# A change to a kernel

A Trainium2 kernel in raw Bass. Each change is traced through the code before it is run; then its result is given, and at the end why.

## The inputs

From the reference program:

~~~python
D_MODEL = 1024
BATCH = 1
SEQ = 256
DEPTH = 2
N_MIXERS = 2
N_MOBA = (DEPTH + 1) // 2
N_GDN = DEPTH // 2
MOBA_HEAD_DIM = 128
MOBA_HEADS = D_MODEL // MOBA_HEAD_DIM
MOBA_WIDTH = MOBA_HEADS * MOBA_HEAD_DIM
MOBA_BLOCK = 256
MOBA_TOP_K = 3
MOBA_Q_CHUNK = 64
MOBA_IN = 4 * MOBA_WIDTH
GDN_HEAD_DIM = 128
GDN_HEADS = D_MODEL // GDN_HEAD_DIM
GDN_WIDTH = GDN_HEADS * GDN_HEAD_DIM
GDN_CONV = 4
GDN_CHUNK = 64
GDN_IN = 4 * GDN_WIDTH + 2 * GDN_HEADS
DEEPNORM_ALPHA = (2.0 * DEPTH) ** 0.25
DEEPNORM_BETA = (8.0 * DEPTH) ** -0.25
LN_EPS = 1e-5
RMS_EPS = 1e-6
L2_EPS = 1e-6
ADA_INIT_SCALE = 0.1
NEG = -1e30
DEPTH_2 = 1
F32 = jnp.float32
EPS = 1e-6
MEM_LEN = 256
GRID_W = 64
CONV_W = 3
ML_HEADS = 4
ML_HEAD_DIM = 128
ML_WIDTH = ML_HEADS * ML_HEAD_DIM
ML_CHUNK = 64
NA_HEADS = 8
NA_HEAD_DIM = 64
NA_WIDTH = NA_HEADS * NA_HEAD_DIM
NA_WIN_ROWS_MAX = 8
NA_WIN_COLS = 16
XA_HEADS = 4
XA_HEAD_DIM = 128
XA_WIDTH = XA_HEADS * XA_HEAD_DIM
N_BRANCHES = 3
D_FF = 2816
def setup_inputs(seed=0):
    out = dict(first_inputs(seed))
    for name, value in second_inputs(seed + 1).items():
        if name != "x":
            out[name + "_2"] = value
    return out
def setup_inputs(seed=0):
    import zlib
    import numpy as np
    out = dict(_drawn_inputs(seed))
    spreads = {}
    factors = {'ln_g': 3.083,
     'gdn_norm_w': 25.836,
     'b_ml_igate_2': 64.0,
     'b_ml_conv_2': 21.582,
     'ml_norm_g_2': 19.131,
     'na_rpb_2': 28.637,
     'mem_norm_g_2': 8.0,
     'b_merge_gate_2': 8.0,
     'b_ffn_conv_2': 20.674,
     'ln_b': 4.091,
     'ffn_norm_g_2': 5.72}
    for name, (base, spread) in spreads.items():
        noise = np.random.default_rng([zlib.crc32(name.encode()), seed]).standard_normal(out[name].shape)
        drawn = base * np.exp(spread * noise) if base else spread * noise
        out[name] = __import__('jax').numpy.asarray(drawn.astype(out[name].dtype))
    for name, factor in factors.items():
        out[name] = (out[name] * factor).astype(out[name].dtype)
    return out
~~~

## The kernel

This version passes the check below. Parts that the changes do not touch are left out, as marked.

~~~python
from contextlib import ExitStack
import numpy as np
import concourse.bass as bass
from concourse import mybir
F32 = mybir.dt.float32
F32R = mybir.dt.float32r
ALU = mybir.AluOpType
ACT = mybir.ActivationFunctionType
X = mybir.AxisListType.X
P = 128
D = 1024
KT = D // P
S = 256
NEG = -1e30
DEPTH = 2
ALPHA = (2.0 * DEPTH) ** 0.25
LN_EPS = 1e-5
EPS = 1e-6
FF = 2816
FT = FF // P
UNIT = 8
GROUP = 4
PAIR = 2
RAW = 4
ADA = 48
LEVELS = 7
STAGES = [("moba_in", 32), ("moba_out", 8), ("gdn_in", 32), ("gdn_out", 8),
          ("mem_kv", 8), ("w_in", 32), ("merge", 24), ("branch", 12), ("w_out", 8), ("ffn_up", 44),
          ("ffn_down", FT)]
FIRST = {}
_n = 0
for _name, _count in STAGES:
    FIRST[_name] = _n
    _n += _count
# ... lines 35 to 43 stand in the diff
COUNT = dict(STAGES)
# ... lines 45 to 52 stand in the diff
          ("merge_b", 24), ("ffn_norm", 8), ("ffn_conv", 66), ("ffn_conv_b", 22),
          ("a_log", 1), ("dt_bias", 1), ("b_ig", 1), ("b_fg", 1)]
PCOL = {}
# ... lines 56 to 62 left out
CCOL = {}
# ... lines 64 to 68 left out
ML_ROWS = 36
def build(nc, io):
    ctx = ExitStack()
    with ctx:
        _program(nc, io, ctx)
def _program(nc, io, ctx):
# ... lines 75 to 81 stand in the diff
        ("_centred", "_scaled", "_x"): [("ln0", KT), ("ln1", KT)],
# ... lines 83 to 90 left out
    for kinds, order in turns.items():
        for kind in kinds:
            at = 0
# ... lines 94 to 97 left out
    def sem(name):
        name = shared.get(name, name)
        if name not in sems:
            sems[name] = ctx.enter_context(nc.semaphore(name))
        return sems[name]
    def after(name, n):
        return sem(name), n + start.get(name, 0)
# ... lines 105 to 107 left out
    in_hi = sb("in_hi", [P, FT, S], F32R)
    in_lo = sb("in_lo", [P, FT, S], F32R)
    x_t = sb("x_t", [P, KT, S])
    proj = sb("proj", [P, 32, S])
# ... lines 112 to 115 left out
    cs = sb("cs", [P, KT])
    mod = sb("mod", [P, 2, 24])
    stat = sb("stat", [P, 2, S])
    ln_bias = sb("ln_bias", [P, 2, KT])
    rows = sb("rows", [ML_ROWS, 6, S])
# ... lines 121 to 123 left out
    small = sb("small", [P, 2, 16])
    work = sb("work", [P, 5 * 1024])
    memkv = sb("memkv", [P, 8, S])
    mem_vnat = sb("mem_vnat", [P, 2, 4 * P])
    ps = ctx.enter_context(nc.psum_tensor("ps", [P, 8, 512], F32))
    def area(at, *shape, of=work):
        v = of[:, at:at + int(np.prod(shape))]
# ... lines 131 to 141 stand in the diff
    fbuf = [area(2048 + 512 * u, 2, S) for u in range(2)]
    eb = [area(2048, 4, S), area(1024, 4, S)]
    ml_vnat = area(0, 2, 4 * P)
    wsum = area(3584, 2, S)
# ... lines 146 to 160 left out
    y_nat = proj[:, 0:KT, :].rearrange("p (t a) b -> p t (a b)", t=2)
# ... lines 162 to 165 left out
    ones = consts[:, CCOL["fw"]:CCOL["fw"] + P]
# ... lines 167 to 169 left out
    def param(name, k=0, n=1, rows_=P):
        return params[0:rows_, PCOL[name] + k:PCOL[name] + k + n]
# ... lines 172 to 174 left out
    def half(bank, k):
        return ps[:, bank, k * S:(k + 1) * S]
    def flat(t):
        return t.rearrange("p a b -> p (a b)")
    loaded, hi_done, lo_done, unit_done, taken = (sem(n) for n in
        ("pair_loaded", "unit_hi", "unit_lo", "unit_multiplied", "bank_taken"))
    def all_taken(name, n=None):
        return GROUP + FIRST[name] + (COUNT[name] if n is None else n)
    block = ctx.enter_context(nc.Block())
    @block.sync
    def _(sp):
        sp.dma_start(params[:], io["params"]).then_inc(sem("params_in"), 16)
        def load(g, src, i=None):
            at = 0 if i is None else i
            if i is not None or g >= RAW:
                sp.wait_ge(lo_done, at * RAW * PAIR + PAIR * (g - RAW + 1))
            sp.dma_start(raw[:, g % RAW, :], src).then_inc(sem(f"slot_in{g % RAW}"), 16)
            if i is not None or g >= 2:
                sp.wait_ge(sem(f"slot_in{(g - 2) % RAW}"), at * 16 + 16 * ((g - 2) // RAW + 1))
                sp.sem_inc(loaded, 1)
# ... lines 195 to 203 left out
        for g in range(2):
            load(g, io["moba_first"][g])
        load(2, io["ada_first"][0])
        sp.dma_start(x_t[:], io["x_t"]).then_inc(sem("x_in"), 16)
        for g in range(3, 10):
# ... lines 209 to 215 stand in the diff
            if start == 0:
                sp.dma_start(consts[:], io["consts"]).then_inc(sem("consts_in"), 16)
# ... lines 218 to 234 stand in the diff
            load_stage(name, head, (pairs - head) // RAW * RAW)
            done = head + (pairs - head) // RAW * RAW
            load_stage(name, done, pairs - done)
        for g in (137, 138):
            sp.wait_ge(sem(f"slot_in{g % RAW}"), 16 * (g // RAW + 1))
            sp.sem_inc(loaded, 1)
# ... lines 241 to 246 left out
    def _(pe):
# ... lines 248 to 300 left out
        def keep_warm(n, bank):
            for _ in range(n):
                pe.matmul(half(bank, 0), ident, consts[:, 0:S], start=True, stop=True)
        def sum_tiles(out, src, ready, name, tiles=KT):
            for k in range(tiles):
                pe.wait_ge(*after(ready, k + 1))
                mm = pe.matmul(out, ones, src[:, k, :], start=(k == 0), stop=(k == tiles - 1))
            mm.then_inc(sem(name), 1)
        def transposes(src, tiles, banks, name, per_bank=2):
# ... lines 310 to 359 left out
        def add_partitions(chunks, name):
            for c in chunks:
                for n in range(KT):
                    mm = pe.matmul(ps[:, 7, c * KT + n:c * KT + n + 1], acc[:, c, n * P:(n + 1) * P], ones[:, 0:1],
                                   start=True, stop=True)
            mm.then_inc(sem(name), 1)
# ... lines 366 to 396 left out
        for p in range(KT):
            ada_products(p)
            if p == 1:
                pe.wait_ge(lo_done, 3)
# ... lines 401 to 404 left out
        pe.wait_ge(lo_done, 4)
        unit(3)
# ... lines 407 to 414 stand in the diff
            for c in range(2):
                mm = pe.transpose(ps[:, bank, c * P:(c + 1) * P], proj[:, 24 + t, c * P:(c + 1) * P], ident)
# ... lines 417 to 432 left out
        high_tile("in1", 7, base=8)
# ... lines 434 to 449 stand in the diff
            mm = pe.matmul(ps[0:40, 6, 0:S], gdn_wg[:, k, :], h_t[:, k, :], start=(k == 0), stop=(k == KT - 1))
        mm.then_inc(sem("gdn_gates"), 1)
        project("gdn_in", None, first_group=1, groups=5)
# ... lines 453 to 471 left out
        for n in range(8):
            u = n % GROUP
            pe.wait_ge(lo_done, LOADED["gdn_in"] + 24 + n + 1)
            pe.wait_ge(taken, FIRST["gdn_in"] + 24 + n + 1)
# ... lines 476 to 483 stand in the diff
        pe.wait_ge(*after("gdn_silu", 6))
        pe.wait_ge(taken, all_taken("gdn_in"))
        for sg in range(2):
# ... lines 487 to 575 left out
            for q, c, p, j, t0, t1 in each():
# ... lines 577 to 580 left out
                if q % 2:
# ... lines 582 to 594 stand in the diff
        first_units("w_in", "in5")
        for k in range(KT):
            mm = pe.matmul(ps[0:64 + ML_ROWS, 6, 0:S], ml_wg[:, k, :], h_t[:, k, :], start=(k == 0), stop=(k == KT - 1))
        mm.then_inc(sem("ml_gates"), 1)
        project("w_in", None, first_group=1, groups=3)
        pe.wait_ge(taken, all_taken("w_in", 16))
# ... lines 601 to 650 left out
        pe.wait_ge(taken, all_taken("w_in", 28))
        transposes(proj[:, 24:28, :], 4, (4, 5), "na_v")
        pe.wait_ge(*after("ml_hsq", 4))
        for h in range(4):
# ... lines 655 to 661 stand in the diff
        attention("na", 8, lambda h: proj[64 * (h % 2):64 * (h % 2) + 64, 16 + h // 2, :],
# ... lines 663 to 665 left out
        pe.wait_ge(taken, all_taken("w_in"))
# ... lines 667 to 682 left out
        def seed(n):
            pe.wait_ge(taken, all_taken("w_out", n + 1))
            for t in range(2):
                pe.matmul(ps[:, 4 + 2 * t + n // 4, (n % 4) * P:(n % 4 + 1) * P], x_t[:, n, t * P:(t + 1) * P], ident,
# ... lines 687 to 696 stand in the diff
        def down(k, t):
# ... lines 698 to 718 left out
    def _(act):
        act_in = [0]
        def link(ins):
            act_in[0] += 1
            ins.then_inc(sem("act_chain"), 1)
            act.wait_ge(*after("act_chain", act_in[0]))
# ... lines 725 to 734 left out
        def high(name, n):
            if FIRST[name] + n >= GROUP:
                act.wait_ge(unit_done, FIRST[name] + n - GROUP + 1)
            high_part(place(name, n), n % GROUP)
# ... lines 739 to 746 left out
        def plain(dst):
            def evac(i, u):
                act.copy(dst[:, bass.ds(i * GROUP + u, 1), :], ps[:, u:u + 1, 0:S]).then_inc(taken, 1)
            return evac
        def split(tag, tiles, src, ready, ready_at, base=0):
            for k in range(tiles):
# ... lines 753 to 770 stand in the diff
        act.wait_ge(*after("params_in", 16))
        act.activation(cs[:], param("c", 0, 8), ACT.Silu).then_inc(sem("cs_ready"), 1)
        act.wait_ge(*after("cs_ready", 1))
        for n in range(GROUP):
            high("moba_in", n)
        for k in range(KT):
            act.wait_ge(sem("ada_rows"), k + 1)
            if k >= 2:
# ... lines 779 to 785 stand in the diff
            act.copy(dst, half(n % GROUP, 0)).then_inc(taken, 1)
# ... lines 787 to 795 left out
        def attention(name, heads, finish, beside=None, round_next=None):
            for h in range(heads + 1):
                if h < heads:
                    act.wait_ge(*after(f"{name}_max", h + 1))
                    for qt in range(2):
                        act.activation(lg[name][h % 2][:, qt, :], lg[name][h % 2][:, qt, :], ACT.Exp,
                                       bias=small[:, 0, 4 * (h % 2) + qt:4 * (h % 2) + qt + 1],
# ... lines 803 to 840 left out
        def moba_finish(h):
            act.wait_ge(*after("moba_out", h + 1))
            act.copy(in_hi[:, 8 + h, :], gated[h % 2]).then_inc(sem("in1_hi"), 1)
# ... lines 844 to 846 left out
        for n in range(KT):
            high("moba_out", n + GROUP)
        squares("ln0", x_t, "ln0_centred")
        root("ln0", LN_EPS)
# ... lines 851 to 857 stand in the diff
                act.copy(in_hi[:, k - 1, :], h_t[:, k - 1, :]).then_inc(sem("in2_hi"), 1)
        def evac_conv(i, u):
            act.wait_ge(*after("conv_free", i * GROUP + (u + 1)))
            act.copy(cin[u][:, 3:3 + S], ps[:, u, 0:S])
            act.activation(proj[:, bass.ds(i * GROUP + u, 1), :], ps[:, u:u + 1, 0:S], ACT.Copy,
                           scale=params[:, bass.ds(i * GROUP + (PCOL["gdn_conv"] + 72 + u), 1)]).then_inc(taken, 1)
        act.wait_ge(*after("ln0_x", KT))
        project("gdn_in", evac_conv, groups=1)
        act.activation(gexp[0:8, 2, 0:1], param("a_log", 0, 1, 8), ACT.Exp).then_inc(sem("gdn_a"), 1)
        act.wait_ge(*after("gdn_gates", 1))
        act.activation(rows[0:8, 3, :], ps[32:40, 6, 0:S], ACT.Sigmoid).then_inc(sem("gdn_rows"), 1)
        act.wait_ge(*after("gdn_z", 1))
        link(act.activation(rows[0:8, 1, :], rows[0:8, 0, :], ACT.Abs))
        link(act.activation(rows[0:8, 1, :], rows[0:8, 1, :], ACT.Exp, scale=-1.0))
        act.activation(rows[0:8, 1, :], rows[0:8, 1, :], ACT.Ln, bias=1.0).then_inc(sem("gdn_ln"), 1)
        project("gdn_in", evac_conv, first_group=1, groups=5)
# ... lines 874 to 888 stand in the diff
        act.copy(gcol[:].rearrange("p a b c -> p (a b c)"), ps[:, 6, 0:32]).then_inc(sem("gdn_col_done"), 1)
        act.wait_ge(*after("gdn_col_done", 1))
        act.activation(gexp[:, 1, :], gcol[:, 0, 1, :], ACT.Exp).then_inc(sem("gdn_e1"), 1)
        for sg in range(2):
# ... lines 893 to 929 left out
            for q in range(2):
# ... lines 931 to 938 stand in the diff
        for n in range(KT):
            high("gdn_out", n + GROUP)
            if n == 3:
                root("mem", EPS)
            if n in (4, 5):
                for k in range(4 * (n - 4), 4 * (n - 3)):
                    act.wait_ge(*after("mem_h", k + 1))
                    act.copy(in_hi[:, 8 + k, :], h_t[:, k, :]).then_inc(sem("in4_hi"), 1)
# ... lines 947 to 991 left out
        for h in range(4):
# ... lines 993 to 999 left out
            act.copy(flat(pt["ml"]), ps[:, 7, :]).then_inc(sem("ml_pt"), 1)
            if h < 3:
                stream("w_in", 22 + 3 * h, proj[:, 22 + 3 * h, :])
            act.wait_ge(*after("ml_pv", h + 1))
# ... lines 1004 to 1011 stand in the diff
            act.wait_ge(*after(f"{name}_pv", h + 1))
            p0 = rows_ * (h % 2) if rows_ == 64 else 0
            t = h // 2 if rows_ == 64 else h
            act.copy(in_hi[p0:p0 + rows_, base + t, :], ps[p0:p0 + rows_, 7, 0:S]).then_inc(sem(f"{name}_high"), 1)
        def gate(n):
            act.wait_ge(unit_done, FIRST["merge"] + n + 1)
            act.activation(proj[:, n, :], half(n % GROUP, 0), ACT.Identity, bias=param("merge_b", n)).then_inc(taken, 1)
# ... lines 1019 to 1025 left out
        act.wait_ge(taken, all_taken("merge"))
        for b in range(3):
            act.activation(proj[:, 8 * b:8 * b + 8, :], proj[:, 8 * b:8 * b + 8, :], ACT.Sigmoid).then_inc(sem("gates"), 1)
        act.wait_ge(taken, all_taken("merge"))
        for n in range(COUNT["branch"]):
            high("branch", n + GROUP)
        split("in7", KT, lambda k: h_t[:, k, :], "merged", lambda k: 9 + k // 2)
        root_table()
        for n in range(KT):
            high("w_out", n + GROUP)
            act.wait_ge(taken, all_taken("w_out", n + 1))
            square("ffn", x_t, n)
        root("ffn", EPS, (3, 1))
        split("in8", KT, lambda k: h_t[:, k, :], "ffn_h", lambda k: k + 1)
        def ffn(i, base):
            first = FIRST["ffn_up"] + GROUP * base
            for m in range(2):
                act.wait_ge(unit_done, i * GROUP + (first + 2 * m + 1))
                act.wait_ge(*after("ffn_pair_free", i * 2 + (2 * base + m + 1)))
                act.copy(cin[m][:, 1:1 + S], ps[:, 2 * m, 0:S]).then_inc(taken, 1)
                act.wait_ge(unit_done, i * GROUP + (first + 2 * m + 2))
                act.copy(fbuf[m][:, 1, :], ps[:, 2 * m + 1, 0:S]).then_inc(taken, 1)
# ... lines 1048 to 1054 left out
                act.activation(fbuf[m][:, 0, :], fbuf[m][:, 0, :], ACT.Gelu_apprx_tanh,
                               bias=params[:, bass.ds(i * 2 + (PCOL["ffn_conv_b"] + 2 * base + m), 1)]
# ... lines 1057 to 1069 left out
        for t in range(2):
            act.wait_ge(sem("down_done"), t + 1)
            for c in range(2):
                if c:
                    act.wait_ge(sem("final_gained"), 2 * t + 1)
# ... lines 1075 to 1085 stand in the diff
        count = [0]
        def link(ins):
            count[0] += 1
            ins.then_inc(sem("dve_chain"), 1)
            dve.wait_ge(*after("dve_chain", count[0]))
        def unit_at(r, i=None, stride=0):
            c = slice((r % PAIR) * UNIT * P, (r % PAIR + 1) * UNIT * P)
            if i is None:
                return raw[:, (r // PAIR) % RAW, c]
            slot = (i * (stride // PAIR) + r // PAIR) % RAW
            return raw[:, bass.ds(slot, 1), c].rearrange("p a b -> p (a b)")
        def low_part(src, u):
            dve.tensor_tensor(w_lo[:, u, :], src, w_hi[:, u, :].bitcast(F32), ALU.subtract).then_inc(lo_done, 1)
        def low(name, n):
            dve.wait_ge(hi_done, FIRST[name] + n + 1)
            low_part(unit_at(place(name, n)), n % GROUP)
# ... lines 1102 to 1104 left out
        def project(name, before=None, first_group=0, groups=None):
# ... lines 1106 to 1111 left out
        def split(tag, tiles, src, base=0):
# ... lines 1113 to 1116 left out
        def h_tile(k):
            return h_t[:, k, :]
# ... lines 1119 to 1132 left out
        def modulation(at, chunks, column, one_plus=None):
            link(dve.tensor_tensor(flat_mod[:, KT * at:KT * (at + chunks)], ps[:, 7, column:column + KT * chunks],
                                   param("ada_b", KT * at, KT * chunks), ALU.add))
            if one_plus is not None:
                scale = flat_mod[:, one_plus * KT:one_plus * KT + KT]
                link(dve.tensor_scalar(scale, scale, 1.0, None, ALU.add))
        pair_of = lambda v: v.rearrange("p (a b) -> p a b", a=2)
        for k in range(KT):
            dve.wait_ge(sem("ada_columns"), k + 1)
            dve.tensor_tensor(pair_of(mod[:, 0, 0:2 * KT])[:, :, k:k + 1], pair_of(ps[:, 6 + k % 2, 0:2]),
                              pair_of(param("ada_b", 0, 2 * KT))[:, :, k:k + 1], ALU.add).then_inc(sem("mod_tile"), 1)
            dve.wait_ge(sem("mod_tile"), k + 1)
# ... lines 1145 to 1156 stand in the diff
                r = MIXED + 2 * u + 1
                dve.wait_ge(loaded, i * (8 // PAIR) + (r // PAIR + 1))
                dve.wait_ge(lo_done, i * 8 + r)
# ... lines 1160 to 1171 stand in the diff
                    dve.wait_ge(*after(f"{name}_scores", h + 1))
# ... lines 1173 to 1180 left out
                if h < heads:
# ... lines 1182 to 1184 left out
                    for qt in range(2):
                        ins = dve.tensor_scalar(lg[name][h % 2][:, qt, :], lg[name][h % 2][:, qt, :], a[:, qt:qt + 1], None, ALU.mult)
# ... lines 1187 to 1197 left out
        def moba_logits(h):
            for qt in range(2):
                ins = dve.scalar_tensor_tensor(lg["moba"][h % 2][:, qt, :], half(4 + h % 2, qt), float(P) ** -0.5,
                                               strip("neg", qt), ALU.mult, ALU.add)
            ins.then_inc(sem("moba_logits"), 1)
        def moba_finish(h):
# ... lines 1204 to 1206 left out
            dve.tensor_tensor(gated[h % 2], half(7, 0), proj[:, 16 + h, :], ALU.mult).then_inc(sem("moba_out"), 1)
            dve.wait_ge(*after("in1_hi", h + 1))
            dve.tensor_tensor(in_lo[:, 8 + h, :], gated[h % 2], in_hi[:, 8 + h, :].bitcast(F32), ALU.subtract
                              ).then_inc(sem("in1_lo"), 1)
# ... lines 1211 to 1227 stand in the diff
            y = half(n % GROUP, 0)
            dve.wait_ge(unit_done, FIRST[name] + (n if unit is None else unit) + 1)
            if gate is None:
                dve.tensor_tensor(x_t[:, n, :], x_t[:, n, :], y, ALU.add).then_inc(taken, 1)
            else:
                dve.scalar_tensor_tensor(x_t[:, n, :], y, gate, x_t[:, n, :], ALU.mult, ALU.add).then_inc(taken, 1)
        def centre(tag):
            dve.wait_ge(*after(f"{tag}_sum", 1))
            for k in range(KT):
                dve.scalar_tensor_tensor(x_t[:, k, :], half(4, 0), -1.0 / D, x_t[:, k, :], ALU.mult, ALU.add
# ... lines 1238 to 1244 stand in the diff
        def low_input(tag, k, src, base=0):
# ... lines 1246 to 1270 stand in the diff
            dve.memset(cin[m][:, 0:3], 0.0).then_inc(sem("edges"), 1)
        def conv(i, u):
            first = FIRST["gdn_in"]
            dve.wait_ge(taken, i * GROUP + (GROUP + first + u + 1))
            tile = proj[:, bass.ds(i * GROUP + u, 1), :]
            for n, tap in enumerate((2, 1, 0)):
                if n:
                    dve.wait_ge(*after("conv_tap", i * 8 + (2 * u + n)))
                ins = dve.scalar_tensor_tensor(tile, cin[u][:, tap:tap + S].rearrange("p (a b) -> p a b", a=1),
# ... lines 1280 to 1291 left out
        for c in range(2):
            ins = dve.tensor_tensor_scan(rows[0:8, 2, c * P:(c + 1) * P], rows[0:8, 4, c * P:(c + 1) * P],
                                         rows[0:8, 0, c * P:(c + 1) * P], 0.0, ALU.add, ALU.add)
        ins.then_inc(sem("gdn_rows"), 1)
        project("gdn_in", conv, first_group=1, groups=5)
        def unit_length(t):
            two = proj[:, 2 * t:2 * t + 2, :]
            dve.wait_ge(*after("gdn_unit_bc", t + 1))
# ... lines 1300 to 1316 stand in the diff
        dve.tensor_tensor(gexp[:, 1, :], gexp[:, 1, :], gcol[:, 1, 1, :], ALU.mult).then_inc(sem("gdn_e1"), 1)
        dve.wait_ge(*after("gdn_unit", 8))
        one = ident.rearrange("p (a b) -> p a b", a=1).to_broadcast([P, 4, P])
        for sg in range(2):
            for p in range(2):
# ... lines 1322 to 1327 left out
                for m in range(2):
# ... lines 1329 to 1332 left out
                    for c in range(2):
                        ins = dve.tensor_scalar(dec[:, 2 * m + c, :], ps[:, m, c * P:(c + 1) * P],
# ... lines 1335 to 1346 left out
            for lv in range(LEVELS):
                for p in range(2):
                    n = (sg * LEVELS + lv) * 2 + p
                    t, tt = tri(8, 2 * sg + p), tri(16, 2 * sg + p)
                    if lv == 0:
                        dve.wait_ge(*after("gdn_p", n + 1))
                        dve.tensor_tensor(t, one, ps[:, 6 + p, :].rearrange("p (a b) -> p a b", a=4), ALU.subtract)
                        dve.tensor_tensor(tt, one, ctm[p], ALU.subtract).then_inc(sem("gdn_t"), 1)
# ... lines 1355 to 1359 left out
                    dve.tensor_tensor(tt, tt, ps[:, 2 * p + 1, :].rearrange("p (a b) -> p a b", a=4), ALU.subtract
                                      ).then_inc(sem("gdn_t"), 1)
            dve.wait_ge(*after("gdn_s1", sg + 1))
# ... lines 1363 to 1368 stand in the diff
                dve.wait_ge(*after("gdn_osq", t + 1))
                src = two
            else:
                dve.wait_ge(*after("gdn_osq", t + 1))
# ... lines 1373 to 1380 stand in the diff
                two = proj[:, 2 * t:2 * t + 2, :]
# ... lines 1382 to 1461 left out
        for h in range(4):
# ... lines 1463 to 1473 left out
            for d in range(2):
                r = h + 32 * d
                ins = dve.tensor_tensor(den[:, 2 * d:2 * d + 2].rearrange("p (a b) -> p a b", b=1),
# ... lines 1477 to 1482 left out
            for qt in range(2):
                ins = dve.tensor_scalar(wsum[:, qt, :], e[:, qt, :], den[:, qt:qt + 1], None, ALU.mult)
            link(ins)
            for qt in range(2):
                dve.scalar_tensor_tensor(wsum[:, qt, :], e[:, 2 + qt, :], den[:, 2 + qt:3 + qt], wsum[:, qt, :],
                                         ALU.mult, ALU.add).then_inc(sem("ml_w"), 1)
            for n in range(3 if h < 3 else 2):
                low("w_in", 20 + 3 * h + n + GROUP)
            dve.wait_ge(*after("ml_o", 1))
# ... lines 1492 to 1499 stand in the diff
            dve.wait_ge(*after("ml_rms_bc", t + 1))
# ... lines 1501 to 1504 left out
        def na_logits(h):
            dve.wait_ge(*after("na_bias", h + 1))
            dve.scalar_tensor_tensor(flat(lg["na"][h % 2]), ps[:, 4 + h % 2, :], 64.0 ** -0.5, flat(bias[h % 2]),
                                     ALU.mult, ALU.add).then_inc(sem("na_logits"), 1)
# ... lines 1509 to 1584 left out
        for t in range(2):
# ... lines 1586 to 1589 left out
            dve.tensor_tensor(y_nat[:, t, 0:512], ps[:, 4 + 2 * t, :], gain[:, 0:512], ALU.mult
                              ).then_inc(sem("final_gained"), 1)
# ... lines 1592 to 1612 stand in the diff
                else:
                    pool.wait_ge(*after(f"{tag}_total", k - 1))
                    ins = pool.tensor_tensor(stat[:, 0, :], stat[:, 0, :], src[:, k, :], ALU.add)
                ins.then_inc(sem(f"{tag}_total"), 1)
# ... lines 1617 to 1619 left out
        for sg in range(2):
            for p in range(2):
                g = 2 * sg + p
                for m in range(2):
                    pool.wait_ge(*after("gdn_qe", 2 * g + m + 1))
                    ins = pool.tensor_tensor(qg[:, 2 * p + m, :], qg[:, 2 * p + m, :], proj[:, 2 * g + m, P:S], ALU.mult)
# ... lines 1626 to 1680 left out
    return np.ascontiguousarray(np.hstack([out[n] for n, _ in CONSTS]).astype(np.float32))
# ... lines 1682 to 1687 left out
def _paired(units):
    return np.ascontiguousarray(units.reshape(-1, PAIR, P, UNIT * P).transpose(0, 2, 1, 3).reshape(-1, P, PAIR * UNIT * P))
# ... lines 1690 to 1701 left out
def kernel(**inputs):
# ... lines 1703 to 1709 left out
    moba_in = _rows_of(_by_output(np.concatenate([moba[:, :2048], moba[:, 3072:], moba[:, 2048:3072]], 1)))
# ... lines 1711 to 1720 stand in the diff
    a["mem_kv"] = _pairs(_by_output(t["w_mem_kv_2"][0]))
    a["w_in"] = _pairs(_by_output(np.concatenate([w_in[:, :2048], w_in[:, 2064:4112]], 1)))
# ... lines 1723 to 1731 left out
    a["x_t"] = _tiles(t["x"][0])
# ... lines 1733 to 1759 left out
    io = {n: nc.dram_tensor(f"in_{n}", v.shape, F32, kind="ExternalInput").ap() for n, v in a.items()}
# ... lines 1761 to 1765 left out
~~~

## The check

Each version is built for the chip and then run in the instruction-level simulator with its race detector on. The run must end, and the outputs must be finite and agree with the reference within bounds. A version can fail by a data race, a semaphore race, a deadlock, NaN or inf, wrong values, a read of memory that it has not written, or a refusal by the build. The simulator fills memory that was never written with NaN and refuses most reads of bytes that still belong to an earlier tile.

## Change 1, to the kernel above

~~~diff
--- before.py
+++ after.py
@@ -35,9 +35,9 @@
 UNITS = _n
 ADA_FIRST = GROUP
 MIXED = ADA_FIRST + 16
-OUT_FIRST = MIXED + 2 * (32 - GROUP)
-ADA_LAST = OUT_FIRST + GROUP
-LOADED = {n: 16 + f + 32 for n, f in FIRST.items()}
+PLAIN = MIXED + 2 * 24
+ADA_LATE = PLAIN + GROUP + 40
+LOADED = {n: f + (40 if n in ("moba_out", "gdn_in") else 48) for n, f in FIRST.items()}
 LOADED["moba_in"] = MIXED - 2 * GROUP
 STRIDE = {n: 8 if n == "moba_in" else 4 for n in FIRST}
 STEP = {n: 2 if n == "moba_in" else 1 for n in FIRST}
@@ -45,8 +45,8 @@
 def place(name, n):
     if name == "moba_in" and n < GROUP:
         return n
-    if name == "moba_out" and n < GROUP:
-        return OUT_FIRST + n
+    if name == "moba_in" and n >= 28:
+        return PLAIN + n - 28
     return LOADED[name] + STRIDE[name] * (n // GROUP) + STEP[name] * (n % GROUP)
 PARAMS = [("c", 8), ("ada_b", 48), ("ln_g", 16), ("ln_b", 16), ("gdn_conv", 96), ("gdn_norm", 1),
           ("ml_conv", 24), ("ml_conv_b", 8), ("ml_norm", 4), ("mix_norm", 8), ("mem_norm", 8),
@@ -75,7 +75,7 @@
     def sb(name, shape, dt=F32):
         return ctx.enter_context(nc.sbuf_tensor(name, shape, dt))
     turns = {
-        ("_total",): [(n, KT - 1) for n in ("ln0", "ln1", "ffn")],
+        ("_total",): [(n, KT - 2) for n in ("ln0", "ln1", "ffn")],
         ("_sum",): [("ln0", 1), ("ln1", 1)],
         ("_root", "_sumsq"): [("ln0", 1), ("mem", 1), ("ln1", 1), ("mix", 1), ("ffn", 1)],
         ("_sq",): [(n, KT) for n in ("ln0", "mem", "ln1", "mix", "ffn")],
@@ -131,11 +131,14 @@
         return v.rearrange("p (a b) -> p a b", a=shape[0]) if len(shape) == 2 else v
     acc = area(0, 4, D)
     sq = area(0, KT, S)
+    first_h = proj[:, 24:32, :]
+    sq_of = {"ln0": proj[:, 24:32, :], "mem": sq, "ln1": sq, "mix": sq, "ffn": sq}
     h_t = area(2048, KT, S)
     vnat = area(0, 2, D)
     lg = {n: [area(2048, 2, S), area(2560, 2, S)] for n in ("na", "xa")}
     pt = {n: area(3072, 2, S) for n in ("ml", "na", "xa")}
     bias = [area(4096, 2, S), area(4608, 2, S)]
+    acc_late = area(0, D, of=memkv[:].rearrange("p a b -> p (a b)"))
     ada_rows = [area(4096 + S * n, S) for n in range(2)]
     cs_wide = area(4608, KT, 32)
     cin = [area((S + 3) * u, S + 3) for u in range(GROUP)]
@@ -209,7 +212,7 @@
             load(g, io["ada_first"][g - 2])
         load(10, io["mixed"][0])
         load(11, io["mixed"][1])
-        for start, stop in ((0, 3), (3, 6)):
+        for start, stop in ((0, 3), (3, 5)):
             with sp.Fori(start, stop) as i:
                 for c in range(RAW):
                     load(12 + c, io["mixed"][bass.ds(i * RAW + (2 + c), 1)].rearrange("a p n -> (a p) n"), i)
@@ -218,17 +221,16 @@
                 sp.dma_start(gdn_wg[:], io["gdn_wg"]).then_inc(sem("gate_w_in"), 16)
                 sp.dma_start(ml_wg[:], io["ml_wg"]).then_inc(sem("gate_w_in"), 16)
         for c in range(2):
-            load(36 + c, io["mixed"][26 + c])
+            load(32 + c, io["mixed"][22 + c])
         for c in range(2):
-            load(38 + c, io["moba_out"][c])
-        for c in range(2):
-            load(40 + c, io["ada_last"][c])
-        for c in range(2):
-            load(42 + c, io["moba_out"][2 + c])
-        for name, units in STAGES[2:]:
+            load(34 + c, io["moba_last"][c])
+        for name, units in STAGES[1:]:
             if name == "ffn_up":
                 sp.wait_ge(*after("na_logits", 8))
                 sp.dma_start(gain, io["final_gain"]).then_inc(sem("gain_in"), 16)
+            if name == "gdn_out":
+                for c in range(4):
+                    load(ADA_LATE // PAIR + c, io["ada_late"][c])
             pairs = units // PAIR
             head = -(LOADED[name] // PAIR) % RAW if pairs > 2 * RAW else 0
             load_stage(name, 0, head)
@@ -407,8 +409,8 @@
         project("moba_in", None, first_group=1, groups=5)
         stream("moba_in", 24)
         pe.wait_ge(*after("consts_in", 16))
-        pe.wait_ge(lo_done, MIXED + 32)
-        add_partitions(range(0, 2), "mod_gate")
+        pe.wait_ge(lo_done, MIXED + 16)
+        add_partitions(range(0, 1), "mod_gate")
         pe.wait_ge(*after("mod_read", 1))
         def turn_v(t, bank):
             pe.wait_ge(taken, all_taken("moba_in", 25 + t))
@@ -434,16 +436,17 @@
         low_tiles("in1", base=8)
         pe.wait_ge(*after("moba_out", 8))
         project_short("moba_out", None, base=8, first=4)
-        def sum_total(bank, tag, name):
-            pe.wait_ge(*after(f"{tag}_total", KT - 1))
-            pe.matmul(half(bank, 0), ones, stat[:, 0, :], start=True, stop=True).then_inc(sem(name), 1)
+        def sum_total(out, tag, last, ready, name):
+            pe.wait_ge(*after(f"{tag}_total", KT - 2))
+            pe.matmul(out, ones, stat[:, 0, :], start=True, stop=False)
+            pe.wait_ge(*ready)
+            pe.matmul(out, ones, last, start=False, stop=True).then_inc(sem(name), 1)
         def sum_squares(tag):
-            sum_tiles(half(5, 0), sq, f"{tag}_sq", f"{tag}_sumsq")
-        sum_total(4, "ln0", "ln0_sum")
-        pe.wait_ge(lo_done, ADA_LAST + GROUP)
-        add_partitions(range(2, 4), "mod_rest")
+            sum_tiles(half(5, 0), sq_of[tag], f"{tag}_sq", f"{tag}_sumsq")
+        sum_total(half(4, 0), "ln0", x_t[:, KT - 1, :], (taken, all_taken("moba_out")), "ln0_sum")
+        add_partitions(range(1, 2), "mod_rest")
         sum_squares("ln0")
-        keep_warm(8, 6)
+        add_partitions(range(2, 3), "mod_rest")
         first_units("gdn_in", "in2")
         pe.wait_ge(*after("gate_w_in", 32))
         for k in range(KT):
@@ -476,8 +479,12 @@
             unit(u)
             if 2 <= n <= 5:
                 length_sums(n - 2)
-        keep_warm(10, 4)
-        pe.wait_ge(*after("gdn_len", 2))
+        pe.wait_ge(lo_done, ADA_LATE + KT)
+        for n in range(KT):
+            mm = pe.matmul(ps[:, 5, n:n + 1], acc_late[:, n * P:(n + 1) * P], ones[:, 0:1], start=True, stop=True)
+        mm.then_inc(sem("mod_last"), 1)
+        pe.wait_ge(*after("mod_read", 2))
+        pe.wait_ge(*after("gdn_len", 1))
         pe.wait_ge(taken, all_taken("gdn_in"))
         spread(rows[0:16, 5, :], range(16), 16, (4, 5, 7, 3), "gdn_unit")
         pe.wait_ge(*after("gdn_unit", 8))
@@ -582,13 +589,13 @@
                     mm.then_inc(sem("gdn_ot"), 1)
         out_sums(1)
         keep_warm(5, 1)
-        pe.wait_ge(*after("gdn_rms", 2))
+        pe.wait_ge(*after("gdn_rms", 1))
         spread(rows[0:8, 5, :], range(8), 8, (4, 5, 6, 7), "gdn_gated")
         first_units("gdn_out", "in3")
         sum_squares("mem")
         project_short("gdn_out", None, first=4)
         keep_warm(3, 6)
-        sum_total(4, "ln1", "ln1_sum")
+        sum_total(half(4, 0), "ln1", x_t[:, KT - 1, :], (taken, all_taken("gdn_out")), "ln1_sum")
         project_short("mem_kv", "in4", base=8, between={1: lambda: sum_squares("ln1"), 4: lambda: sum_squares("mix")})
         pe.wait_ge(taken, all_taken("mem_kv"))
         transposes(memkv[:, 4:8, :], 4, (4, 5), "mem_v")
@@ -655,7 +662,7 @@
             mm = pe.matmul(ps[0:4, 6, 0:S], pick(h, 4), gsq[:, h, :], start=(h == 0), stop=(h == 3))
         mm.then_inc(sem("ml_hsum"), 1)
         stream("w_in", 31)
-        pe.wait_ge(*after("ml_root", 2))
+        pe.wait_ge(*after("ml_root", 1))
         pe.wait_ge(*after("na_v_natural", 2))
         spread(rows[0:4, 0, :], range(4), 4, (6, 7), "ml_rms")
         pe.wait_ge(*after("ml_rms", 2))
@@ -687,10 +694,9 @@
                           start=(n % 4 == 0), stop=False)
         for n in range(KT - 1):
             seed(n)
-        pe.wait_ge(*after("ffn_total", KT - 1))
-        pe.matmul(half(3, 1), ones, stat[:, 0, :], start=True, stop=True).then_inc(sem("ffn_sumsq"), 1)
+        sum_total(half(3, 1), "ffn", sq[:, KT - 1, :], after("ffn_sq", KT), "ffn_sumsq")
         seed(KT - 1)
-        keep_warm(7, 2)
+        keep_warm(3, 2)
         first_units("ffn_up", "in8")
         project("ffn_up", None, first_group=1, groups=10)
         first = FIRST["ffn_down"]
@@ -753,18 +759,20 @@
                 act.wait_ge(*after(ready, ready_at(k)))
                 act.copy(in_hi[:, base + k, :], src(k)).then_inc(sem(f"{tag}_hi"), 1)
         def square(tag, src, k):
-            act.activation(sq[:, k, :], src[:, k, :], ACT.Square).then_inc(sem(f"{tag}_sq"), 1)
+            act.activation(sq_of[tag][:, k, :], src[:, k, :], ACT.Square).then_inc(sem(f"{tag}_sq"), 1)
         def squares(tag, src, ready=None):
             for k in range(KT):
                 if ready:
                     act.wait_ge(*after(ready, k + 1))
                 square(tag, src, k)
         def root_table():
-            link(act.activation(small[:, 1, 13:14], eps_col(EPS), ACT.Sqrt))
+            link(act.activation(small[:, 1, 13:14], eps_col(EPS), ACT.Ln))
+        def inverse_root(out, total, eps, mean, done):
+            link(act.activation(out, total, ACT.Ln, bias=eps, scale=mean))
+            act.activation(out, out, ACT.Exp, scale=-0.5).then_inc(sem(done), 1)
         def root(tag, eps, at=(5, 0)):
             act.wait_ge(*after(f"{tag}_sumsq", 1))
-            act.activation(stat[:, 1, :], half(*at), ACT.Sqrt, bias=eps_col(eps), scale=1.0 / D
-                           ).then_inc(sem(f"{tag}_root"), 1)
+            inverse_root(stat[:, 1, :], half(*at), eps_col(eps), 1.0 / D, f"{tag}_root")
         def eps_col(eps):
             return small[:, 1, 15:16] if eps == LN_EPS else small[:, 1, 14:15]
         act.sem_inc(taken, GROUP)
@@ -779,7 +787,8 @@
                 act.wait_ge(sem("ada_columns"), k - 1)
             act.copy(ada_rows[k % 2], half(4 + k % 2, 0)).then_inc(sem("ada_copied"), 1)
             act.wait_ge(*after("h0", k + 1))
-            act.copy(in_hi[:, k, :], h_t[:, k, :]).then_inc(sem("in0_hi"), 1)
+            act.copy(in_hi[:, k, :], first_h[:, k, :]).then_inc(sem("in0_hi"), 1)
+            act.activation(x_t[:, k, :], x_t[:, k, :], ACT.Copy, scale=ALPHA).then_inc(sem("x_alpha"), 1)
         project("moba_in", plain(proj), groups=6)
         def copy_out(name, n, dst):
             act.wait_ge(unit_done, FIRST[name] + n + 1)
@@ -851,7 +860,7 @@
         for k in range(KT + 1):
             if k < KT:
                 act.wait_ge(*after("ln0_scaled", k + 1))
-                act.activation(h_t[:, k, :], sq[:, k, :], ACT.Identity, bias=ln_bias[:, 0, k:k + 1],
+                act.activation(h_t[:, k, :], sq_of["ln0"][:, k, :], ACT.Identity, bias=ln_bias[:, 0, k:k + 1],
                                scale=mod[:, 1, 8 + k:9 + k]).then_inc(sem("h1"), 1)
             if k >= 1:
                 act.wait_ge(*after("h1", k))
@@ -874,15 +883,17 @@
         for n in range(8):
             act.wait_ge(unit_done, FIRST["gdn_in"] + 24 + n + 1)
             act.copy(proj[:, 24 + n, :], half(n % GROUP, 0)).then_inc(taken, 1)
-            high("gdn_in", 24 + n + GROUP)
+            if n < GROUP:
+                high("gdn_in", 28 + n)
+            else:
+                high("gdn_out", n - GROUP)
             if n < 6:
                 act.wait_ge(*after("conv_free", GROUP + 4 * (n + 1)))
                 act.activation(proj[:, 4 * n:4 * n + 4, :], proj[:, 4 * n:4 * n + 4, :], ACT.Silu
                                ).then_inc(sem("gdn_silu"), 1)
             if n == 6:
                 act.wait_ge(*after("gdn_sum", 4))
-                act.activation(rows[0:16, 5, :], ps[0:16, 7, 0:S], ACT.Sqrt, bias=small[0:16, 1, 14:15]
-                               ).then_inc(sem("gdn_len"), 1)
+                inverse_root(rows[0:16, 5, :], ps[0:16, 7, 0:S], small[0:16, 1, 14:15], 1.0, "gdn_len")
         act.wait_ge(taken, all_taken("gdn_in"))
         act.activation(proj[:, 24:32, :], proj[:, 24:32, :], ACT.Silu).then_inc(sem("gdn_silu"), 1)
         act.wait_ge(*after("gdn_cols", 1))
@@ -931,8 +942,7 @@
                 act.wait_ge(*after("gdn_ot", 2 * sg + q + 1))
                 act.copy(flat(proj[:, 4 * sg + 2 * q:4 * sg + 2 * q + 2, :]), ps[:, 2 + q, :]).then_inc(sem("gdn_o"), 1)
         act.wait_ge(*after("gdn_osum", 2))
-        act.activation(rows[0:8, 5, :], ps[0:8, 0, 0:S], ACT.Sqrt, bias=small[0:8, 1, 14:15], scale=1.0 / P
-                       ).then_inc(sem("gdn_rms"), 1)
+        inverse_root(rows[0:8, 5, :], ps[0:8, 0, 0:S], small[0:8, 1, 14:15], 1.0 / P, "gdn_rms")
         split("in3", KT, lambda k: proj[:, k, :], "gdn_gated", lambda k: k // 2 + 1)
         act.wait_ge(*after("mem_in", 16))
         squares("mem", proj[:, 8:16, :])
@@ -1004,8 +1014,7 @@
             act.activation(gsq[:, h, :], half(7, 0), ACT.Square).then_inc(sem("ml_hsq"), 1)
         natural("na_v", 4, (4, 5), vnat)
         act.wait_ge(*after("ml_hsum", 1))
-        act.activation(rows[0:4, 0, :], ps[0:4, 6, 0:S], ACT.Sqrt, bias=small[0:4, 1, 14:15], scale=1.0 / P
-                       ).then_inc(sem("ml_root"), 1)
+        inverse_root(rows[0:4, 0, :], ps[0:4, 6, 0:S], small[0:4, 1, 14:15], 1.0 / P, "ml_root")
         stream("w_in", 31, proj[:, 31, :])
         split("in6m", 4, lambda k: proj[:, k, :], "ml_rms", lambda k: k // 2 + 1, base=8)
         def high_of(name, base, h, rows_):
@@ -1075,11 +1084,11 @@
                 act.activation(dump[:, c * 512:(c + 1) * 512], ps[:, 4 + 2 * t + c, :], ACT.Square,
                                accum_out=small[:, 0, 4 * t + c:4 * t + c + 1]).then_inc(sem("final_sq"), 1)
             act.wait_ge(sem("final_sum"), t + 1)
-            act.activation(small[:, 0, 4 * t + 2:4 * t + 3], small[:, 0, 4 * t + 2:4 * t + 3], ACT.Sqrt,
-                           bias=eps_col(EPS), scale=1.0 / D).then_inc(sem("final_root"), 1)
+            inverse_root(small[:, 0, 4 * t + 2:4 * t + 3], small[:, 0, 4 * t + 2:4 * t + 3], eps_col(EPS), 1.0 / D,
+                         "final_scale")
             act.wait_ge(sem("final_scale"), t + 1)
             act.wait_ge(sem("final_gained"), 2 * t + 2)
-            act.activation(y_nat[:, t, 0:512], y_nat[:, t, 0:512], ACT.Copy, scale=small[:, 0, 4 * t + 3:4 * t + 4]
+            act.activation(y_nat[:, t, 0:512], y_nat[:, t, 0:512], ACT.Copy, scale=small[:, 0, 4 * t + 2:4 * t + 3]
                            ).then_inc(sem("final_left"), 1)
     @block.vector
     def _(dve):
@@ -1145,12 +1154,12 @@
             dve.sem_inc(lo_done, PAIR)
             if k == 0:
                 dve.wait_ge(*after("x_in", 16))
-            dve.tensor_scalar(h_t[:, k, :], x_t[:, k, :], mod[:, 0, 8 + k:9 + k], mod[:, 0, k:k + 1], ALU.mult, ALU.add
+            dve.tensor_scalar(first_h[:, k, :], x_t[:, k, :], mod[:, 0, 8 + k:9 + k], mod[:, 0, k:k + 1], ALU.mult, ALU.add
                               ).then_inc(sem("h0"), 1)
             dve.wait_ge(*after("in0_hi", k + 1))
-            dve.tensor_tensor(in_lo[:, k, :], h_tile(k), in_hi[:, k, :].bitcast(F32), ALU.subtract
+            dve.tensor_tensor(in_lo[:, k, :], first_h[:, k, :], in_hi[:, k, :].bitcast(F32), ALU.subtract
                               ).then_inc(sem("in0_lo"), 1)
-        dve.wait_ge(*after("acc_zero", 2))
+        dve.wait_ge(*after("acc_zero", 1))
         with dve.Fori(0, 6) as i:
             for u in range(GROUP):
                 low_in_loop("moba_in", i, u)
@@ -1160,12 +1169,6 @@
                 a = acc[:, bass.ds(i // 2, 1), :].rearrange("p a b -> p (a b)")
                 dve.scalar_tensor_tensor(a, unit_at(r, i, 8), cs[:, bass.ds((i % 2) * GROUP + u, 1)], a,
                                          ALU.mult, ALU.add).then_inc(lo_done, 1)
-        def add_modulation(n):
-            r = MIXED + 2 * n + 1 if n < 28 else ADA_LAST + n - 28
-            dve.wait_ge(loaded, r // PAIR + 1)
-            dve.wait_ge(lo_done, r)
-            dve.scalar_tensor_tensor(acc[:, n // KT, :], unit_at(r), cs[:, n % KT:n % KT + 1], acc[:, n // KT, :],
-                                     ALU.mult, ALU.add).then_inc(lo_done, 1)
         def attention(name, heads, logits, finish, beside=None):
             for h in range(heads + 1):
                 if h < heads:
@@ -1211,17 +1214,12 @@
         dve.wait_ge(*after("moba_z", 1))
         dve.wait_ge(*after("mod_gate", 1))
         modulation(2, 1, 0)
-        modulation(5, 1, KT)
         dve.sem_inc(sem("mod_read"), 1)
         def beside_moba(n):
             if n in (0, 1, 3, 5):
                 low("moba_in", {0: 28, 1: 29, 3: 30, 5: 31}[n])
-            if n in (0, 2, 4, 6):
-                add_modulation(24 + n // 2)
             if n in (7, 8, 9, 10):
                 low("moba_out", n - 7)
-            if n in (11, 12, 13, 14):
-                add_modulation(17 + n)
         dve.wait_ge(*after("consts_in", 16))
         attention("moba", 8, moba_logits, moba_finish, beside=beside_moba)
         def residual(name, n, gate=None, unit=None):
@@ -1238,7 +1236,6 @@
                                          ).then_inc(sem(f"{tag}_centred"), 1)
         def invert(tag):
             dve.wait_ge(*after(f"{tag}_root", 1))
-            link(dve.reciprocal(stat[:, 1, :], stat[:, 1, :]))
         def scaled(src, dst, gain, k, done):
             dve.scalar_tensor_tensor(dst[:, k, :], src[:, k, :], param(gain[0], gain[1] + k),
                                      stat[:, 1, :], ALU.mult, ALU.mult).then_inc(sem(done), 1)
@@ -1246,25 +1243,25 @@
             dve.wait_ge(*after(f"{tag}_hi", k + 1))
             dve.tensor_tensor(in_lo[:, base + k, :], src, in_hi[:, base + k, :].bitcast(F32), ALU.subtract
                               ).then_inc(sem(f"{tag}_lo"), 1)
-        dve.wait_ge(*after("x_alpha", 1))
+        dve.wait_ge(*after("x_alpha", KT))
         for n in range(KT):
             residual("moba_out", n, mod[:, 0, 16 + n:17 + n])
             low("moba_out", n + GROUP)
         centre("ln0")
-        dve.wait_ge(*after("mod_rest", 1))
-        modulation(3, 2, 2 * KT, one_plus=4)
+        dve.wait_ge(*after("mod_rest", 2))
+        modulation(3, 2, KT, one_plus=4)
         link(dve.tensor_tensor(ln_bias[:, 0, :], param("ln_b", 0, KT), mod[:, 1, 8:16], ALU.mult))
         link(dve.tensor_tensor(ln_bias[:, 0, :], ln_bias[:, 0, :], mod[:, 1, 0:8], ALU.add))
         link(dve.tensor_scalar(ln_bias[:, 1, :], param("ln_b", 0, KT), ALPHA, None, ALU.mult))
         invert("ln0")
         for k in range(KT + 2):
             if k < KT:
-                scaled(x_t, sq, ("ln_g", 0), k, "ln0_scaled")
+                scaled(x_t, sq_of["ln0"], ("ln_g", 0), k, "ln0_scaled")
             if k >= 2:
                 low_input("in2", k - 2, h_tile(k - 2))
         dve.wait_ge(*after("ln0_scaled", KT))
         for k in range(KT):
-            dve.tensor_scalar(x_t[:, k, :], sq[:, k, :], ALPHA, ln_bias[:, 1, k:k + 1], ALU.mult, ALU.add
+            dve.tensor_scalar(x_t[:, k, :], sq_of["ln0"][:, k, :], ALPHA, ln_bias[:, 1, k:k + 1], ALU.mult, ALU.add
                               ).then_inc(sem("ln0_x"), 1)
         dve.wait_ge(*after("ln0_x", KT))
         for m in range(GROUP):
@@ -1300,17 +1297,30 @@
             dve.scalar_tensor_tensor(two, two, float(P) ** -0.5 if t < 4 else 1.0,
                                      ps[:, (4, 5, 7, 3)[t % 4], :].rearrange("p (a b) -> p a b", a=2),
                                      ALU.mult, ALU.mult).then_inc(sem("gdn_unit"), 1)
+        def late_gate(k):
+            r = ADA_LATE + k
+            dve.wait_ge(loaded, r // PAIR + 1)
+            dve.wait_ge(lo_done, r)
+            if k == 0:
+                ins = dve.tensor_scalar(acc_late, unit_at(r), cs[:, 0:1], None, ALU.mult)
+            else:
+                ins = dve.scalar_tensor_tensor(acc_late, unit_at(r), cs[:, k:k + 1], acc_late, ALU.mult, ALU.add)
+            ins.then_inc(lo_done, 1)
         for n in range(8):
-            low("gdn_in", 24 + n + GROUP)
+            if n < GROUP:
+                low("gdn_in", 28 + n)
+            else:
+                late_gate(2 * n - 8)
+                late_gate(2 * n - 7)
             if n < 4:
                 dve.wait_ge(*after("gdn_silu", n + 1))
                 if n == 3:
                     dve.wait_ge(*after("gdn_sum", 1))
                 dve.tensor_tensor(lsq[:, 4 * n % 12:4 * n % 12 + 4, :], proj[:, 4 * n:4 * n + 4, :],
                                   proj[:, 4 * n:4 * n + 4, :], ALU.mult).then_inc(sem("gdn_sq"), 1)
-            if n == 6:
-                dve.wait_ge(*after("gdn_len", 1))
-                dve.reciprocal(rows[0:16, 5, :], rows[0:16, 5, :]).then_inc(sem("gdn_len"), 1)
+        dve.wait_ge(*after("mod_last", 1))
+        link(dve.tensor_tensor(mod[:, 1, 2 * KT:3 * KT], ps[:, 5, 0:KT], param("ada_b", 5 * KT, KT), ALU.add))
+        dve.sem_inc(sem("mod_read"), 1)
         for t in range(8):
             unit_length(t)
         dve.wait_ge(*after("gdn_e1", 1))
@@ -1363,6 +1373,8 @@
             dve.tensor_copy(flat(s1), ps[:, 5, :]).then_inc(sem("gdn_s1s"), 1)
             dve.wait_ge(*after("gdn_v1", sg + 1))
             dve.tensor_copy(flat(v1), ps[:, 4, :]).then_inc(sem("gdn_v1s"), 1)
+        for n in range(GROUP):
+            low("gdn_out", n)
         for t in range(4):
             two = proj[:, 2 * t:2 * t + 2, :]
             if t < 2:
@@ -1373,8 +1385,6 @@
                 src = ps[:, t, :].rearrange("p (a b) -> p a b", a=2)
             dve.scalar_tensor_tensor(two, src, param("gdn_norm"), proj[:, 24 + 2 * t:26 + 2 * t, :],
                                      ALU.mult, ALU.mult).then_inc(sem("gdn_weighted"), 1)
-        dve.wait_ge(*after("gdn_rms", 1))
-        dve.reciprocal(rows[0:8, 5, :], rows[0:8, 5, :]).then_inc(sem("gdn_rms"), 1)
         dve.wait_ge(*after("gdn_weighted", 4))
         for t in range(KT // 2 + 1):
             if t < KT // 2:
@@ -1492,8 +1502,6 @@
             dve.wait_ge(*after("ml_hsq", h + 1))
             dve.scalar_tensor_tensor(proj[:, h, :], half(7, 0), param("ml_norm", h), proj[:, 12 + h, :],
                                      ALU.mult, ALU.mult).then_inc(sem("ml_h"), 1)
-        dve.wait_ge(*after("ml_root", 1))
-        dve.reciprocal(rows[0:4, 0, :], rows[0:4, 0, :]).then_inc(sem("ml_root"), 1)
         dve.wait_ge(*after("ml_h", 4))
         for t in range(2):
             two = proj[:, 2 * t:2 * t + 2, :]
@@ -1592,21 +1600,15 @@
             dve.wait_ge(sem("final_sq"), 2 * t + 2)
             a = small[:, 0, 4 * t:4 * t + 4]
             dve.tensor_tensor(a[:, 2:3], a[:, 0:1], a[:, 1:2], ALU.add).then_inc(sem("final_sum"), 1)
-            dve.wait_ge(sem("final_root"), t + 1)
-            dve.reciprocal(a[:, 3:4], a[:, 2:3]).then_inc(sem("final_scale"), 1)
             dve.wait_ge(sem("final_scale"), t + 1)
             dve.wait_ge(sem("final_gained"), 2 * t + 2)
-            dve.tensor_scalar(y_nat[:, t, 512:D], y_nat[:, t, 512:D], a[:, 3:4], None, ALU.mult
+            dve.tensor_scalar(y_nat[:, t, 512:D], y_nat[:, t, 512:D], a[:, 2:3], None, ALU.mult
                               ).then_inc(sem("final_right"), 1)
     @block.gpsimd
     def _(pool):
-        pool.memset(acc[:, 0:2, :], 0.0).then_inc(sem("acc_zero"), 1)
-        pool.wait_ge(*after("in0_lo", KT))
-        pool.memset(acc[:, 2:4, :], 0.0).then_inc(sem("acc_zero"), 1)
-        pool.wait_ge(*after("h0", KT))
-        pool.tensor_scalar(x_t[:], x_t[:], ALPHA, None, ALU.mult).then_inc(sem("x_alpha"), 1)
+        pool.memset(acc[:, 0:3, :], 0.0).then_inc(sem("acc_zero"), 1)
         def total(tag, src, ready):
-            for k in range(1, KT):
+            for k in range(1, KT - 1):
                 pool.wait_ge(*ready(k))
                 if k == 1:
                     ins = pool.tensor_tensor(stat[:, 0, :], src[:, 0, :], src[:, 1, :], ALU.add)
@@ -1711,10 +1713,11 @@
     moba_out = _rows_of(_by_output(t["moba_w_out"][0]))
     ada = t["ada_w"].reshape(2, KT, P, 3, KT, P)
     a["ada_first"] = np.ascontiguousarray(ada[0, :, :, 0:2].transpose(3, 1, 0, 2, 4).reshape(KT, P, PAIR * D))
-    rest = np.concatenate([ada[b, :, :, c].reshape(KT, P, D) for b, c in ((0, 2), (1, 2), (1, 0), (1, 1))])
+    rest = np.concatenate([ada[b, :, :, c].reshape(KT, P, D) for b, c in ((0, 2), (1, 0), (1, 1), (1, 2))])
     a["moba_first"] = _paired(moba_in[:GROUP])
-    a["mixed"] = _paired(np.stack([moba_in[GROUP:], rest[:28]], 1).reshape(56, P, D))
-    a["ada_last"] = _paired(rest[28:])
+    a["mixed"] = _paired(np.stack([moba_in[GROUP:28], rest[:24]], 1).reshape(48, P, D))
+    a["moba_last"] = _paired(moba_in[28:])
+    a["ada_late"] = _paired(rest[24:])
     a["moba_out"] = _paired(moba_out)
     a["gdn_in"] = _pairs(_by_output(gdn[:, :4096]))
     a["gdn_out"] = _pairs(_by_output(t["gdn_w_out"][0]))
~~~

### Trace

1. Hunks in order.
- Constants and `place`: `PLAIN`, `ADA_LATE` and `LOADED` replace `OUT_FIRST` and `ADA_LAST`.
- `turns`: `_total` drops to KT-2.
- Areas: `first_h` and `sq_of["ln0"]` go to `proj[:, 24:32]`; `acc_late` goes to `memkv` columns 0..1023.
- sync: mixed loop 3..5, then `moba_last` and `ada_late`.
- PE: `mod_gate` takes chunk 0, `mod_rest` chunks 1 and 2, `mod_last` uses bank 5; `sum_total` becomes two matmuls; the root waits drop from 2 to 1.
- ACT: `inverse_root` (Ln, Exp), x scaled by `ALPHA`, `gdn_out` highs after `gdn_in` 31.
- DVE: reciprocals and `add_modulation` removed, `late_gate` added, `gdn_out` lows moved.
- Pool: one memset of three chunks, a shorter `total`.
- Host: `rest` reordered, arrays repacked.

2. Do load numbers agree with `place`? MIXED = 4+16 = 20, PLAIN = 68, ADA_LATE = 112. Mixed holds 24+24 = 48 units, 24 pairs: g=10,11, then five trips of four at 12..31 (mixed 2..21), then 32,33 (mixed 22,23). `moba_last` takes 34,35, units 68..71. `moba_out` starts at 32+40 = 72, pair 36. `gdn_in` is at 40+40 = 80, pair 40, ending at 112. `ada_late` is pairs 56..59, units 112..119. `gdn_out` is at 72+48 = 120. There are 230 stage units plus 48, 278 in all, so the last pair is 138, matching `for g in (137, 138)`. The numbering holds.

3. Does the new stretch deadlock? DVE trips n=0..3 do `low("gdn_in", 28+n)`; n=4 does late 0,1; n=7 does late 6,7, r=118,119. Pair 59 counts as loaded once load 61 is issued, which needs `lo_done` >= 2*(61-3) = 116, reached after late 3. ACT at n=4 takes `gdn_out` 0, unit 120, pair 60; loaded 61 needs load 62, hence `lo_done` 118. At n=6 pair 61 needs load 63, hence 120. DVE trips 4..7 wait only on `loaded` and `lo_done`, and earlier trips need `gdn_silu` 1..4, which ACT posts at n=0..3. No cycle forms. `dve.wait_ge(lo_done, r)` orders each addition into `acc_late`.

4. Is w_hi overwritten early by `high("gdn_out", 0)`? It waits for `unit_done` of `gdn_in` unit 28, the same slot 0. That is the condition needed. The moved `low("gdn_out", n)` calls count 120..123 after the late 119, so `lo_done` stays in unit order.

5. Late gate in PSUM: PE waits `lo_done` 120, writes bank 5 columns 0..7 and increments `mod_last`. DVE reads them into `mod[:, 1, 16:24]` with `param("ada_b", 40, 8)`, then increments `mod_read` to 2. PE waits for 2 before `spread` reuses bank 5. Chunk (1,2) is flat chunk 5, so the columns agree. Who else uses memkv then is in left-out lines.

6. Early modulation: `mod_gate` needs chunk 0, made in trips i=0,1. Eight additions and eight lows give 20+16 = 36, exactly `MIXED + 16`. Chunks 1 and 2 end at 68; PE must pass later `lo_done` values for `moba_in` 28..31 and `moba_out` before `mod_rest`. Columns 8..23 of bank 7 match `modulation(3, 2, KT, one_plus=4)`, and two calls meet the wait for 2. The removed `ADA_LAST` wait is thus covered.

7. Do acc bytes survive? acc[:,0:3] is work 0..3071. `h_t` begins at 2048, but the first h now lives in proj 24..31, so the single memset no longer meets it. `project("moba_in", ..., groups=6)` fills proj 0..23; tiles 24.. are written after `unit_done`, whose products need the completed first input. The later `h_t` write follows `ln0_scaled`, which follows `mod_rest` 2. `sq` at 0..2047 would overlap acc[:,1]; for ln0 it is redirected to proj 24..31.

8. `vnat = area(0, 2, D)` also covers acc[:,1] (1024..2047), now read only after attention. If MoBA places its turned V there, chunk (1,0) becomes finite rubbish. The printed use of `vnat` is `natural("na_v", 4, (4, 5), vnat)`, much later. The destination for `turn_v` is left out, and width D fits eight MoBA heads, so this is a serious open risk rather than a shown fault.

9. Roots: `link` waits for Ln to complete before Exp reads the same bytes. Exp(-0.5 Ln(v+eps)) is the reciprocal root; the single increment matches each wait for 1. In the final stage DVE writes column 4t+2, ACT rewrites it in place, and both readers wait `final_scale` t+1. Biases keep eps above zero, so Ln stays finite. ACT reads of PSUM are legal according to the Trainium skill's PSUM page.

10. Totals: Pool runs k=1..6, six increments, equal to KT-2. Tile 7 arrives through `taken` for ln0 and ln1, and through `ffn_sq` KT for ffn. The two matmuls use start True then False in one bank, with no other group started there between them. Centring waits for the sum, after Pool's reads of x_t.

11. `x_alpha`: ACT scales tile k after `h0` k+1, so DVE has finished reading it, and eight increments meet `after("x_alpha", KT)`. `sq_of["ln0"]` is read until `ln0_x` KT, which ACT waits for before `gdn_in` evacuations. That reuse is ordered.

12. Printed counts, waits and new operands all close. The riskiest access is the late read of acc[:,1]; the redirect of `sq_of["ln0"]` closes its one printed overlap, while V's place stays unseen. A pass is forecast narrowly, with wrong values the likeliest failure.

Verdict before the run: it passes the check (chance of passing: 60 in 100).

### Result

The version failed with a data race.

~~~text
PsumBankConflict: PSUM bank conflict (core 0): PE WRITE(ps) and the earlier DVE READ(ps) both use PSUM bank 7, partitions 0-31, and nothing orders them: the earlier instruction is DVE instruction #696 and engine PE is only synchronized with DVE instructions through #693.
Prior Instruction I-9126 : DVE TensorScalarPtr wait:S[ml_hsq]>=4 out=[dt.float32@proj_set+768:[[8192, 128], [1, 256]]] in=[dt.float32@ps_set+3584:[[4096, 128], [1, 256]], dt.float32@params_set+220:[[361, 128], [1, 1]], dt.float32@proj_set+3840:[[8192, 128], [1, 256]]] op0=AluOpType.mult reverse0=False op1=AluOpType.mult reverse1=False apply_transpose=False is_tensor_scalar_addr=False is_scalar_tensor_tensor=True is_tensor_tensor_scan=False negate_second_output=False  update:S[ml_h]++1
Current Instruction I-4042 :  PE Matmult out=[dt.float32@ps_set+3584:[[4096, 128], [1, 256]]] in=[dt.float32@rows_set:[[1536, 4], [1, 256]], dt.float32@consts_set+2:[[2463, 4], [0, 128]]] start_tensor_calc=True stop_tensor_calc=True tile_size=(32, 128) tile_position=(0, 0) 
~~~

## Trying a fix

The message pairs PE's bank 7 write (I-4042) with DVE read I-9126, instruction #696; PE knows DVE only through #693. I-9126 is the fourth `ml_h` product, reading `half(7, 0)`; I-4042 comes from `spread(rows[0:4, 0, :], range(4), 4, (6, 7), "ml_rms")`. The second `ml_root` increment came from DVE's reciprocal, queued after all four products. The change lowered that wait to 1, which ACT alone supplies, so PE must wait for `ml_h` 4. The same slip stands at `ffn`: six totals prove only `w_out` tiles 0..6 taken, yet `sum_total` writes `half(3, 1)` before its `ffn_sq` wait, while DVE's tile 7 residual may read `half(3, 0)`. A wait for all `w_out` takes before the call supplies that order and leaves `ln0` and `ln1` alone.

~~~diff
--- before.py
+++ after.py
@@ -664,4 +664,5 @@
         stream("w_in", 31)
         pe.wait_ge(*after("ml_root", 1))
+        pe.wait_ge(*after("ml_h", 4))
         pe.wait_ge(*after("na_v_natural", 2))
         spread(rows[0:4, 0, :], range(4), 4, (6, 7), "ml_rms")
@@ -695,4 +696,5 @@
         for n in range(KT - 1):
             seed(n)
+        pe.wait_ge(taken, all_taken("w_out"))
         sum_total(half(3, 1), "ffn", sq[:, KT - 1, :], after("ffn_sq", KT), "ffn_sumsq")
         seed(KT - 1)
~~~

Both waits name the DVE reads that the PE writes follow. `ml_h` reaches 4 once ACT has posted `ml_hsq` 4, for which PE already waits, so no cycle forms. The `w_out` count is the one `seed(KT - 1)` already awaits, and needs no later PE work. `gdn_len` is covered by `mod_read` 2, and the `gdn_rms` spread avoids banks 2 and 3. What remains is a hidden fault in the later stages or wrong values, which the race cut short. Chance of passing: 80 in 100.

The patched version passed the check.

The pass confirms that the `ml_h` wait cures the reported conflict; the patched version was not run on a chip. The `ffn` wait was not tested alone. Its cause rests partly on left-out lines, the `ffn` call of `total` and the `w_out` call of `residual`, which the try does not say. That wait adds real order and gives up the first `ffn` matmul's overlap with the last take from bank 3.

## Why change 1 failed

The deciding rule, from the Trainium skill's PSUM page, is that two engines must not touch one bank and quadrant at once, whichever columns they use. It measures TensorE writes against VectorE reads as `PSUM_COLLISION` with mostly wrong data, so a chip is open to harm whenever the two overlap (not run). At the reported pair, the order had come from the count that the reciprocal posted behind these reads on VectorE's in-order queue; ACT posts its `ml_root` count without waiting for them.

The trace in hindsight. Step 9 fell short: "the single increment matches each wait for 1" holds for the counts, but the step did not list what the removed `dve.reciprocal(rows[0:4, 0, :], ...)` had ordered. The `ml_h` loop printed just above it reads `half(7, 0)`, and `spread` names banks `(6, 7)`.

Step 10 also fell short. It closed the `ffn` total with "no other group started there", without asking who still reads bank 3. The old wait for `ffn_total` KT-1 likely included square 7, hence `taken` for `w_out` unit 7; the calls are left out. Total KT-2 and `seed(6)` reach only unit 6, so the first matmul into `half(3, 1)` could meet the `residual` read of `half(3, 0)`. No run showed this second conflict, since the first stopped the check earlier; the patched version waits it out.

Step 12's claim that printed waits "all close" falls with both. Step 8's concern about `vnat` did not show in the passing run.

To carry over. When an instruction that posts a semaphore is removed and the wait lowered, list the earlier accesses on its in-order queue that the wait also covered. Unless another wait still orders them, check what the waiting engine touches next: the same bytes, or any bytes of the same PSUM bank and quadrant. Do the same when a matmul is moved ahead of part of its old wait.
